# A change to a kernel

A Trainium2 kernel in Tile for eight cores. Each change is traced through the code before it is run; then its result is given, and at the end why.

## The inputs

From the reference program:

~~~python
D_MODEL = 1024
BATCH = 1
SEQ = 512
DEPTH = 2
N_MEM = 256
RMS_EPS = 1e-6
N_SUBNORMS = 6
ML_HEADS = 4
ML_QK_DIM = D_MODEL // 2 // ML_HEADS
ML_V_DIM = D_MODEL // ML_HEADS
ML_CHUNK = 64
ML_GATE_CAP = 15.0
ML_IN_WIDTH = 2 * ML_HEADS * ML_QK_DIM + 2 * D_MODEL + 2 * ML_HEADS
SB_HEADS = 16
SB_HEAD_DIM = D_MODEL // SB_HEADS
SB_BLOCK = 128
XA_HEADS = 4
XA_HEAD_DIM = D_MODEL // XA_HEADS
D_FF = -(-8 * D_MODEL // (3 * 256)) * 256
N_ML_LAYERS = (DEPTH + 1) // 2
N_SB_LAYERS = DEPTH // 2
kernel_name = "hybrid_mlstm_stickbreak_memxattn_trunk"
_drawn_inputs = setup_float32
def setup_float32(seed: int = 0) -> dict:
    key = jax.random.key(0)
    ks = jax.random.split(key, 16)
    def w(k, shape, fan_in):
        return jax.random.normal(k, shape, jnp.float32) * (fan_in ** -0.5)
    x = jax.random.normal(ks[0], (BATCH, SEQ, D_MODEL), jnp.float32)
    mem = jax.random.normal(ks[1], (BATCH, N_MEM, D_MODEL), jnp.float32)
    mem_norm_gain = 1.0 + 0.02 * jax.random.normal(ks[2], (D_MODEL,), jnp.float32)
    norm_gains = 1.0 + 0.02 * jax.random.normal(ks[3], (DEPTH, N_SUBNORMS, D_MODEL), jnp.float32)
    ml_w_in = w(ks[4], (N_ML_LAYERS, D_MODEL, ML_IN_WIDTH), D_MODEL)
    kb1, kb2 = jax.random.split(ks[5])
    b_in = 0.01 * jax.random.normal(kb1, (N_ML_LAYERS, ML_HEADS), jnp.float32)
    b_f = jnp.linspace(3.0, 6.0, ML_HEADS)[None, :] + 0.01 * jax.random.normal(kb2, (N_ML_LAYERS, ML_HEADS), jnp.float32)
    ml_b_gate = jnp.concatenate([b_in, b_f], axis=-1)
    ml_head_gain = 1.0 + 0.02 * jax.random.normal(ks[6], (N_ML_LAYERS, D_MODEL), jnp.float32)
    ml_w_out = w(ks[7], (N_ML_LAYERS, D_MODEL, D_MODEL), D_MODEL)
    sb_w_qkv = w(ks[8], (N_SB_LAYERS, D_MODEL, 3 * D_MODEL), D_MODEL)
    sb_w_out = w(ks[9], (N_SB_LAYERS, D_MODEL, D_MODEL), D_MODEL)
    xa_w_q = w(ks[10], (DEPTH, D_MODEL, D_MODEL), D_MODEL)
    xa_w_kv = w(ks[11], (DEPTH, D_MODEL, 2 * D_MODEL), D_MODEL)
    xa_w_o = w(ks[12], (DEPTH, D_MODEL, D_MODEL), D_MODEL)
    ffn_w_gate_up = w(ks[13], (DEPTH, D_MODEL, 2 * D_FF), D_MODEL)
    ffn_w_down = w(ks[14], (DEPTH, D_FF, D_MODEL), D_FF)
    return {"x": x, "mem": mem, "mem_norm_gain": mem_norm_gain, "norm_gains": norm_gains,
            "ml_w_in": ml_w_in, "ml_b_gate": ml_b_gate, "ml_head_gain": ml_head_gain, "ml_w_out": ml_w_out,
            "sb_w_qkv": sb_w_qkv, "sb_w_out": sb_w_out,
            "xa_w_q": xa_w_q, "xa_w_kv": xa_w_kv, "xa_w_o": xa_w_o,
            "ffn_w_gate_up": ffn_w_gate_up, "ffn_w_down": ffn_w_down}
def setup_float32(seed=0):
    import zlib
    import numpy as np
    out = dict(_drawn_inputs(seed))
    spreads = {}
    factors = {}
    for name, (base, spread) in spreads.items():
        noise = np.random.default_rng([zlib.crc32(name.encode()), seed]).standard_normal(out[name].shape)
        drawn = base * np.exp(spread * noise) if base else spread * noise
        out[name] = __import__('jax').numpy.asarray(drawn.astype(out[name].dtype))
    for name, factor in factors.items():
        out[name] = (out[name] * factor).astype(out[name].dtype)
    return out
def setup_inputs():
    return {k: jnp.asarray(v).astype(jnp.bfloat16) for k, v in setup_float32(0).items()}
~~~

## The kernel

This version passes the check below. Parts that the changes do not touch are left out, as marked.

~~~python
from concourse import mybir
import concourse.bass as bass
BF = mybir.dt.bfloat16
F32 = mybir.dt.float32
AF = mybir.ActivationFunctionType
ALU = mybir.AluOpType
AX = mybir.AxisListType
G8 = [list(range(8))]
EPS = 1e-6
NEG = -1.0e30
LNEXP = "natural_log_exp_and_others"
EXPTANH = "exp_and_others"
H4 = ("core_a", "core_b")
ALL = ("core_a", "core_b", "hbm")
def input_shard_spec():
    return {
        "mem": (None, "hbm", None),
        "xa_w_q": (None, None, H4),
        "xa_w_o": (None, H4, None),
        "ffn_w_down": (None, ALL, None),
        "ml_head_gain": (None, ALL),
    }
def kernel(tc, ins, outs):
    nc = tc.nc
    with (
        tc.sbuf_pool(name="const", bufs=1) as cp,
        tc.sbuf_pool(name="wt", bufs=1) as wp,
        tc.sbuf_pool(name="act", bufs=1) as ap,
        tc.psum_pool(name="ps", bufs=8) as pp,
    ):
        with tc.manual_schedule():
            body(tc, nc, ins, outs, cp, wp, ap, pp)
def body(tc, nc, ins, outs, cp, wp, ap, pp):
    uid = [0]
    gate = [None]
    def load(out, in_):
        d = nc.sync.dma_start(out=out, in_=in_)
        if gate[0] is not None:
            tc.add_manual_dep(
                d.ins,
                gate[0].ins.name,
                mybir.DependencyInfo(mybir.DependencyClass.Sync, mybir.DependencyReason.DATA),
                reason="load after",
            )
            gate[0] = None
        return d
    def ps(shape, dt=F32):
        uid[0] += 1
        return pp.tile(shape, dt, name=f"ps{uid[0]}", tag="ps")
    def sb(shape, dt=BF, name="t", tag=None, bufs=None, pool=None):
        uid[0] += 1
        kw = {}
        if tag is not None:
            kw["tag"] = tag
        if bufs is not None:
            kw["bufs"] = bufs
        return (pool or ap).tile(shape, dt, name=f"{name}{uid[0]}", **kw)
    V, S, T, G = nc.vector, nc.scalar, nc.tensor, nc.gpsimd
    sync = nc.sync
    xt = sb([128, 4, 1024], BF, "xt", tag="hg", bufs=2)
    for i in range(4):
        load(out=xt[:, i, :], in_=ins["x"][0][128 * i : 128 * i + 128, :])
    pid = sync.partition_id()
    hid = pid // 2
    vpid = V.partition_id()
    vh = vpid // 2
    def kview(a):
        return a.rearrange("(k p) n -> p k n", p=128)
    grow = sb([105, 128], BF, "grow", pool=cp)
    S.dma_start(out=grow[0:96, :], in_=ins["norm_gains"][:, :, :].rearrange("l i (k p) -> (l i k) p", p=128))
    S.dma_start(out=grow[96:104, :], in_=ins["mem_norm_gain"][:].rearrange("(k p) -> k p", p=128))
    S.dma_start(out=grow[104:105, :], in_=ins["ml_head_gain"][:, :])
    bg = sb([1, 8], BF, "bg", pool=cp)
    S.dma_start(out=bg[:], in_=ins["ml_b_gate"][:, :])
    S.preload_act_table_set(LNEXP)
    wml = sb([128, 8, 520], BF, "wml", pool=wp, tag="win")
    win = ins["ml_w_in"][0]
    load(out=wml[:, :, 128:136], in_=kview(win[:, 3072:3080]))
    load(out=wml[:, :, 0:128], in_=kview(win[:, bass.ds(pid * 128 + 1024, 128)]))
    load(out=wml[:, :, 264:392], in_=kview(win[:, bass.ds(hid * 128 + 512, 128)]))
    load(out=wml[:, :, 136:264], in_=kview(win[:, bass.ds(hid * 128, 128)]))
    load(out=wml[:, :, 392:520], in_=kview(win[:, bass.ds(pid * 128 + 2048, 128)]))
    memt = sb([128, 1024], BF, "memt", pool=cp)
    load(out=memt[:], in_=ins["mem"][0])
    wxa = []
    def load_xa(l):
        w = sb([128, 8, 768], BF, "wxa", pool=wp, tag="A", bufs=1)
        load(out=w[:, :, 0:256], in_=kview(ins["xa_w_kv"][l][:, bass.ds(hid * 256, 256)]))
        load(out=w[:, :, 256:512], in_=kview(ins["xa_w_q"][l]))
        load(out=w[:, :, 512:768], in_=kview(ins["xa_w_kv"][l][:, bass.ds(hid * 256 + 1024, 256)]))
        wo = sb([128, 2, 1024], BF, "wxo", pool=wp, tag="wxo", bufs=2)
        load(out=wo[:], in_=ins["xa_w_o"][l].rearrange("(d p) n -> p d n", p=128))
        wxa.append((w, wo))
    def load_out(name):
        w = sb([128, 8, 1024], BF, "wout", pool=wp, tag="wout", bufs=1)
        for q in range(4):
            load(out=w[:, 2 * q : 2 * q + 2, :], in_=kview(ins[name][0])[:, 2 * q : 2 * q + 2, :])
        return w
    ffw = []
    def load_gu(l):
        wgu = sb([128, 8, 704], BF, "wgu", pool=wp, tag="wgu", bufs=1)
        g = ins["ffn_w_gate_up"][l]
        for kk in range(2):
            for c in range(2):
                load(
                    out=wgu[:, 4 * kk : 4 * kk + 4, 352 * c : 352 * c + 352],
                    in_=kview(g[512 * kk : 512 * kk + 512, bass.ds(pid * 352 + 2816 * c, 352)]),
                )
        ffw.append([wgu, None])
    def load_dn(l):
        wdn = sb([128, 3, 1024], BF, "wdn", pool=wp, tag="wdn", bufs=1)
        d = ins["ffn_w_down"][l]
        load(out=wdn[:, 0:2, :], in_=kview(d[0:256, :]))
        load(out=wdn[0:96, 2, :], in_=d[256:352, :])
        ffw[l][1] = wdn
    load_xa(0)
    xo = sb([64, 1024], BF, "xo", pool=cp)
    load(out=xo[:], in_=ins["x"][0][bass.ds(pid * 64, 64), :])
    wout0 = load_out("ml_w_out")
    def load_sb():
        wsb = sb([128, 8, 384], BF, "wsb", pool=wp, tag="win")
        for j in range(3):
            load(out=wsb[:, :, 128 * j : 128 * j + 128], in_=kview(ins["sb_w_qkv"][0][:, bass.ds(pid * 128 + 1024 * j, 128)]))
        return wsb
    def tri(dt, cmp, base, pat, cm, fill, init, name):
        t = sb([128, 128], dt, name, pool=cp)
        G.memset(t[:], init)
        G.affine_select(out=t[:], in_=t[:], compare_op=cmp, fill=fill, base=base, pattern=[[pat, 128]], channel_multiplier=cm)
        return t
    def const(shape, dt, v, name):
        t = sb(shape, dt, name, pool=cp)
        V.memset(t[:], v)
        return t
    zc = const([128, 1], F32, 0.0, "zc")
    epsc = const([128, 1], F32, EPS, "epsc")
    ident = tri(BF, ALU.not_equal, 0, -1, 1, 1.0, 0.0, "ident")
    triU = tri(F32, ALU.is_ge, 0, 1, -1, 0.0, 1.0, "triU")
    identf = tri(F32, ALU.not_equal, 0, -1, 1, 1.0, 0.0, "identf")
    maskM = tri(BF, ALU.is_ge, 0, 1, -1, NEG, 0.0, "maskM")
# ... lines 140 to 146 left out
    onec = const([128, 1], F32, 1.0, "onec")
    n15 = const([128, 1], F32, -15.0, "n15")
    prowb = const([1, 128], BF, 1.0, "prowb")
    nrow = const([1, 128], F32, -1.0, "nrow")
    pn = const([33, 128], F32, 0.0, "pn")
    V.memset(pn[0:1, :], -1.0)
    V.memset(pn[32:33, :], 1.0)
    asw = const([128, 4, 33], F32, 0.0, "asw")
    Rw = sb([33, 512], F32, "Rw", tag="th", bufs=2)
    V.memset(Rw[:], 0.0)
    onesf = const([128, 128], F32, 1.0, "onesf")
    o1024 = const([128, 128], BF, 1.0 / 1024, "o1024")
    ones = const([128, 128], BF, 1.0, "ones")
    o256 = const([128, 128], BF, 1.0 / 256, "o256")
    nones = const([128, 128], BF, -1.0, "nones")
    def act(out, in_, f, scale=1.0, bias=None, accum=None):
        kw = {}
        if accum is not None:
            kw["accum_out"] = accum
        return S.activation(out, in_, f, bias=(zc[: in_.shape[0], :] if bias is None else bias), scale=scale, **kw)
    def rstd_of(out, ss, scale):
        tmp = sb(list(out.shape), F32, "lnv", tag=f"lnv{'_'.join(map(str, out.shape))}", bufs=2)
        act(tmp[:], ss, AF.Ln, scale=scale, bias=epsc[: out.shape[0], :])
        act(out, tmp[:], AF.Exp, scale=-0.5)
    mm = T.matmul
    def warm(n):
        if n <= 0:
            return
        p = ps([128, 512])
        for _ in range(n):
            mm(p[:], lhsT=ident[:], rhs=ident[:].unsqueeze(1).broadcast_to([128, 4, 128]), start=True, stop=True)
    def s8(t):
        return t.rearrange("p (s f) -> p s f", s=8)
    def fl(t):
        return t.rearrange("p a b c -> p a (b c)")
    def coll(*dsts):
        return tc.collective(replica_groups=G8, shared_outs=list(dsts), sems=len(dsts))
    def a2a(cc, i, dst, src):
        inc = cc.remote_dma_broadcast_einops(dst, src, remote_sem=cc.sems[i], rearrange="R p S f -> S p R f")
        cc.wait_inc(cc.sems[i], inc, acquire=[dst])
    def ag(cc, i, dst, src):
        inc = cc.remote_dma_broadcast_einops(dst, src, remote_sem=cc.sems[i], repeat="R p f -> S p R f")
        cc.wait_inc(cc.sems[i], inc, acquire=[dst])
    warm(4)
    ssx = sb([128, 4], F32, "ssx")
    rsx = sb([128, 4], F32, "rsx")
    lnx = sb([128, 4], F32, "lnx")
    hT = sb([128, 8, 512], BF, "hT", tag="hg", bufs=2)
    gps = ps([128, 105], BF)
    T.transpose(gps[:], grow[:], ident[0:105, 0:105])
    GT = sb([128, 105], F32, "GT", pool=cp)
    V.tensor_copy(GT[:], gps[:])
    def gain(l, i):
        return GT[:, (l * 6 + i) * 8 : (l * 6 + i) * 8 + 8]
    def gb(l, i, n, k0=0, nk=8):
        return gain(l, i)[:, k0 : k0 + nk].unsqueeze(2).broadcast_to([128, nk, n])
    for i in range(4):
        junk = sb([128, 1024], BF, "junk", tag="junk", bufs=1)
        act(junk[:], xt[:, i, :], AF.Square, accum=ssx[:, i : i + 1])
        tp = ps([128, 8, 128], BF)
        for k in range(8):
            T.transpose(tp[:, k, :], xt[:, i, 128 * k : 128 * k + 128], ident[:])
        V.tensor_tensor(hT[:, :, 128 * i : 128 * i + 128], tp[:], gb(0, 0, 128), ALU.mult)
        warm(2)
    bps = ps([128, 8])
    mm(bps[:], lhsT=prowb[:], rhs=bg[:], start=True, stop=True)
    bsel = sb([128, 2], F32, "bsel")
    V.tensor_copy(bsel[:, 0:1], bps[:, bass.ds(vh, 1)])
    V.tensor_copy(bsel[:, 1:2], bps[:, bass.ds(vh + 4, 1)])
    act(lnx[:], ssx[:], AF.Ln, scale=1.0 / 1024, bias=epsc[:])
    act(rsx[:], lnx[:], AF.Exp, scale=-0.5)
    rsb = sb([128, 4], BF, "rsb")
    V.tensor_copy(rsb[:], rsx[:])
    Vt = sb([128, 4, 128], BF, "Vt")
    gall = sb([128, 4, 2], F32, "gall")
    for i in range(4):
        vp = ps([128, 136])
        for k in range(8):
            mm(vp[:], lhsT=hT[:, k, 128 * i : 128 * i + 128], rhs=wml[:, k, 0:136], start=(k == 0), stop=(k == 7))
        rs = rsx[:, i : i + 1]
        V.scalar_tensor_tensor(gall[:, i, 0:1], vp[:, bass.ds(vh + 128, 1)], rs, bsel[:, 0:1], ALU.mult, ALU.add)
        V.scalar_tensor_tensor(gall[:, i, 1:2], vp[:, bass.ds(vh + 132, 1)], rs, bsel[:, 1:2], ALU.mult, ALU.add)
        S.mul(Vt[:, i, :], vp[:, 0:128], rs)
    qT = sb([128, 512], BF, "qT", tag="c512", bufs=4)
    kT = sb([128, 512], BF, "kT", tag="c512", bufs=4)
    og = sb([128, 512], BF, "og", tag="c512", bufs=4)
    def proj(c0):
        p = ps([128, 512])
        for k in range(8):
            mm(p[:], lhsT=wml[:, k, c0 : c0 + 128], rhs=hT[:, k, :], start=(k == 0), stop=(k == 7))
        return p
    V.tensor_scalar(gall[:], gall[:], 600.0, None, ALU.min)
    ge = sb([128, 4, 2], F32, "ge")
    act(ge[:], gall[:], AF.Exp, scale=2.0 / 15)
    V.tensor_scalar(ge[:], ge[:], 1.0, None, ALU.add)
    rc = sb([128, 4, 2], F32, "rcg")
    V.reciprocal(rc[:], ge[:])
    ef = sb([128, 4], F32, "ef")
    act(ef[:], rc[:, :, 1], AF.Exp, scale=30.0, bias=n15[:])
    ig = sb([128, 4], F32, "ig")
    V.tensor_scalar(ig[:], rc[:, :, 0], -30.0, 15.0, ALU.mult, ALU.add)
    lfn = sb([128, 4], F32, "lfn")
    act(lfn[:], ef[:], AF.Ln, bias=onec[:])
    rbp = ps([128, 512])
    for i in range(4):
        mm(rbp[:, 128 * i : 128 * i + 128], lhsT=rsb[:, i : i + 1].broadcast_to([128, 128]), rhs=ident[:], start=True, stop=True)
    rb = sb([128, 512], BF, "rb", tag="c512", bufs=4)
    S.copy(rb[:], rbp[:])
    memn = sb([128, 1024], BF, "memn", tag="Bloc", bufs=1)
    ssm = sb([128, 1], F32, "ssm")
    junk = sb([128, 1024], BF, "junk", tag="junk", bufs=1)
    act(junk[:], memt[:], AF.Square, accum=ssm[:])
    rsm = sb([128, 1], F32, "rsm")
    rstd_of(rsm[:], ssm[:], 1.0 / 1024)
    kp = proj(264)
    V.tensor_copy(kT[:], kp[:])
    cf = ps([128, 4])
    mm(cf[:], lhsT=triU[:], rhs=lfn[:], start=True, stop=False)
    mm(cf[:, 1:4], lhsT=onesf[:], rhs=lfn[:, 0:3], start=False, stop=False)
    mm(cf[:, 2:4], lhsT=onesf[:], rhs=lfn[:, 0:2], start=False, stop=False)
    mm(cf[:, 3:4], lhsT=onesf[:], rhs=lfn[:, 0:1], start=False, stop=True)
    V.tensor_tensor(asw[:, :, 0], ig[:], cf[:], ALU.add)
    V.tensor_copy(asw[:, :, 32], cf[:])
    V.tensor_scalar(memn[:], memt[:], rsm[:], None, ALU.mult)
    qp = ps([128, 512])
    def qproj(a, b):
        for k in range(a, b):
            mm(qp[:], lhsT=wml[:, k, 136:264], rhs=hT[:, k, :], start=(k == 0), stop=(k == 7))
    qproj(0, 3)
    arow = ps([33, 512])
    for i in range(4):
        mm(arow[:, 128 * i : 128 * i + 128], lhsT=asw[:, i, :], rhs=identf[:], start=True, stop=True)
    V.tensor_tensor_scan(Rw[0:1, :], arow[0:1, :], zc[0:1, :].broadcast_to([1, 512]), 0.0, ALU.max, ALU.max)
    S.copy(Rw[32:33, :], arow[32:33, :])
    asb = sb([128, 4], F32, "asb")
    V.scalar_tensor_tensor(asb[:], lnx[:], -0.5, asw[:, :, 0], ALU.mult, ALU.add)
    qproj(3, 8)
    V.scalar_tensor_tensor(qT[:], qp[:], 128.0 ** -0.5, rb[:], ALU.mult, ALU.mult)
    Mb = ps([128, 512])
    mm(Mb[:], lhsT=nrow[:], rhs=Rw[0:1, :], start=True, stop=True)
    sps = []
    s0 = ps([128, 512])
    s1 = ps([128, 512])
    s2 = ps([128, 512])
    for j, (t, o) in enumerate(((s0, 0), (s1, 0), (s2, 0), (s2, 256))):
        w = 512 - 128 * j
        mm(t[:, o : o + w], lhsT=kT[:, 128 * j : 128 * j + 128], rhs=qT[:, 128 * j : 512], start=True, stop=True, skip_group_check=True)
        sps.append(t[:, o : o + w])
    Ds = [sb([128, 512 - 128 * j], BF, "DT", tag=f"w{512 - 128 * j}", bufs=4) for j in range(4)]
    for j in range(3):
        act(Ds[j][:, 128:], Mb[:, 128 * j + 128 : 512], AF.Exp, bias=asb[:, j : j + 1])
    op = ps([128, 512])
    for k in range(8):
        if k == 4:
            for i in range(4):
                mm(Mb[:, 128 * i : 128 * i + 128], lhsT=ident[:], rhs=maskM[:], start=False, stop=(i == 3), skip_group_check=True)
        mm(op[:], lhsT=wml[:, k, 392:520], rhs=hT[:, k, :], start=(k == 0), stop=(k == 7))
    nmb = ps([128, 512])
    mm(nmb[:], lhsT=pn[:], rhs=Rw[:], start=True, stop=True)
    PTm = []
    for j in range(4):
        w = 512 - 128 * j
        act(Ds[j][:, 0:128], Mb[:, 128 * j : 128 * j + 128], AF.Exp, bias=asb[:, j : j + 1])
        PTm.append(sb([128, w], BF, "PTm", tag=f"w{w}", bufs=4))
    def ptm(j):
        V.tensor_tensor(PTm[j][:], sps[j], Ds[j][:], ALU.mult)
    memT = sb([128, 8, 128], BF, "memT", pool=cp)
    def mem_T(hf):
        tp = ps([128, 4, 128], BF)
        for k in range(4):
            T.transpose(tp[:, k, :], memn[:, 512 * hf + 128 * k : 512 * hf + 128 * k + 128], ident[:])
        V.tensor_tensor(
            memT[:, 4 * hf : 4 * hf + 4, :], tp[:], GT[:, 96 + 4 * hf : 100 + 4 * hf].unsqueeze(2).broadcast_to([128, 4, 128]), ALU.mult
        )
    AB = {}
    def xa_kv(l, c0, sc):
        w = wxa[l][0]
        t = sb([128, 2, 128], BF, "kvT", tag="kvT", bufs=2)
        p = ps([128, 2, 128])
        for d in range(2):
            for k in range(8):
                mm(p[:, d, :], lhsT=w[:, k, c0 + 128 * d : c0 + 128 * d + 128], rhs=memT[:, k, :], start=(k == 0), stop=(k == 7))
        V.tensor_scalar(t[:], p[:], sc, None, ALU.mult)
        return t
    def xa_A(l):
        w = wxa[l][0]
        KT = xa_kv(l, 0, 1.0 / 16)
        yield
        wqT = sb([128, 2, 1024], BF, "wqT", tag="wqT", bufs=1)
        for d in range(2):
            tp = ps([128, 1024], BF)
            for k in range(8):
                T.transpose(tp[:, 128 * k : 128 * k + 128], w[:, k, 256 + 128 * d : 384 + 128 * d], ident[:])
            V.tensor_copy(wqT[:, d, 0:512], tp[:, 0:512])
            S.copy(wqT[:, d, 512:1024], tp[:, 512:1024])
            yield
        Aloc = sb([128, 8, 128], BF, "Aloc", tag="Aloc", bufs=1)
        AB["A", l] = Aloc
        pa = []
        for hf in range(2):
            p = ps([128, 4, 128])
            for k in range(4):
                for d in range(2):
                    mm(p[:, k, :], lhsT=wqT[:, d, 512 * hf + 128 * k : 512 * hf + 128 * k + 128], rhs=KT[:, d, :], start=(d == 0), stop=(d == 1))
            pa.append(p)
        yield
        for hf in range(2):
            V.tensor_tensor(
                Aloc[:, 4 * hf : 4 * hf + 4, :], pa[hf][:], gain(l, 2)[:, 4 * hf : 4 * hf + 4].unsqueeze(2).broadcast_to([128, 4, 128]), ALU.mult
            )
        yield
    def xa_B(l):
        wo = wxa[l][1]
        VT = xa_kv(l, 512, 1.0)
        yield
        Bloc = sb([128, 1024], BF, "Bloc", tag="Bloc", bufs=1)
        for hf in range(2):
            p = ps([128, 512])
            for d in range(2):
                mm(p[:], lhsT=VT[:, d, :], rhs=wo[:, d, 512 * hf : 512 * hf + 512], start=(d == 0), stop=(d == 1))
            if hf == 0:
                S.copy(Bloc[:, 512 * hf : 512 * hf + 512], p[:])
            else:
                AB["Bi", l] = V.tensor_copy(Bloc[:, 512 * hf : 512 * hf + 512], p[:])
        AB["B", l] = Bloc
        yield
    def xa_bufs(l):
        AB["AA", l] = sb([128, 8, 1024], BF, "Aall", pool=wp, tag="Aall", bufs=1)
        AB["BB", l] = sb([128, 8, 1024], BF, "Ball", pool=wp, tag="Ball", bufs=1)
    def send_A(cc, i, l):
        ag(cc, i, AB["AA", l][:], AB["A", l][:].rearrange("p k m -> p (k m)"))
    def send_B(cc, i, l):
        ag(cc, i, AB["BB", l][:], AB["B", l][:])
    def run(*gens):
        for g in gens:
            for _ in g:
                pass
    xa_bufs(0)
    fA, fB = xa_A(0), xa_B(0)
    mem_T(0)
    mem_T(1)
    ptm(0)
    ptm(1)
    oc = sb([128, 512], BF, "oc", tag="c512", bufs=4)
    V.tensor_tensor(oc[:], op[:], rb[:], ALU.mult)
    V.tensor_scalar(oc[:], oc[:], -60.0, None, ALU.max)
    ptm(2)
    ptm(3)
    V.tensor_scalar(nmb[:], nmb[:], 34.0, None, ALU.min)
    oe = sb([128, 512], F32, "oe", tag="th", bufs=2)
    act(oe[:], oc[:], AF.Exp, scale=-1.0)
    act(oe[:], oe[:], AF.Ln, bias=onec[:])
    act(og[:], oe[:], AF.Exp, scale=-1.0)
    den = ps([128, 512])
    for j in range(4):
        mm(den[:, 128 * j : 512], lhsT=ones[:], rhs=PTm[j][:], start=(j == 0), stop=(j == 3))
    num = ps([128, 512])
    for j in range(4):
        mm(num[:, 128 * j : 512], lhsT=Vt[:, j, :], rhs=PTm[j][:], start=(j == 0), stop=(j == 3))
    snd = sb([128, 8, 3, 64], BF, "msnd", tag="fsnd", bufs=1)
    dab = sb([128, 512], BF, "dab", tag="c512", bufs=4)
    emb = sb([128, 512], BF, "emb", tag="c512", bufs=4)
    act(dab[:], den[:], AF.Abs)
    act(emb[:], nmb[:], AF.Exp)
    V.tensor_copy(snd[:, :, 1, :], s8(num[:]))
    V.scalar_tensor_tensor(snd[:, :, 0, :], s8(num[:]), GT[:, 104:105], s8(og[:]), ALU.mult, ALU.mult)
    V.tensor_tensor(snd[:, :, 2, :], s8(emb[:]), s8(dab[:]), ALU.max)
    rcv = sb([128, 8, 3, 64], BF, "mrcv", tag="aT", bufs=1)
    with coll(fl(rcv[:]), AB["AA", 0][:], AB["BB", 0][:]) as cc:
        a2a(cc, 0, fl(rcv[:]), fl(snd[:]))
        run(fA)
        send_A(cc, 1, 0)
        run(fB)
        send_B(cc, 2, 0)
    gate[0] = AB["Bi", 0]
    load_gu(0)
    xT0p = ps([128, 512], BF)
    for k in range(8):
        T.transpose(xT0p[:, 64 * k : 64 * k + 64], xo[:, 128 * k : 128 * k + 128], ident[0:64, 0:64])
    xT = sb([128, 8, 64], BF, "xT", tag="xT", bufs=2)
    V.tensor_copy(xT[:], s8(xT0p[:]))
    GGs = {}
    def gg(l, i, l2, i2):
        if (l, i) not in GGs:
            t = sb([128, 8], F32, "gg", pool=cp)
            V.tensor_tensor(t[:], gain(l, i), gain(l2, i2), ALU.mult)
            GGs[l, i] = t
        return GGs[l, i]
    def bc8(t, f0, nf):
        return t[:, f0 : f0 + nf].unsqueeze(2).broadcast_to([128, nf, 64])
    PIECES = ((0, 4), (4, 2), (6, 2))
    class Post:
        def __init__(self, xT, l, i, nxt=None):
            self.xT, self.l, self.i, self.nxt = xT, l, i, nxt
            self.p = ps([128, 64])
            self.yg = sb([128, 8, 64], BF, "yg", tag="yg", bufs=1)
            self.g = gain(l, i)
            self.pend = []
            self.n = 0
            if nxt is not None:
                self.G = gg(l, i, *nxt)
                self.xg = sb([128, 8, 64], BF, "xg", tag="xg", bufs=1)
                V.tensor_tensor(self.xg[:], xT[:], gb(*nxt, 64), ALU.mult)
                self.ygg = sb([128, 8, 64], BF, "ygg", tag="ygg", bufs=1)
        def piece(self, y, f0, nf):
            sq = sb([128, nf, 64], BF, "sq", tag=f"sq{nf}", bufs=2)
            act(sq[:], y, AF.Square)
            c = slice(f0, f0 + nf)
            if self.nxt is not None:
                V.tensor_tensor(self.ygg[:, c, :], y, bc8(self.G, f0, nf), ALU.mult)
            V.tensor_tensor(self.yg[:, c, :], y, bc8(self.g, f0, nf), ALU.mult)
            self.pend.append((sq, nf))
        def stats(self):
            for sq, nf in self.pend:
                for k in range(nf):
                    mm(self.p[:], lhsT=o1024[:], rhs=sq[:, k, :], start=(self.n == 0), stop=(self.n == 7))
                    self.n += 1
            self.pend = []
        def end(self, wm=0, parts=((0, 4), (4, 4))):
            if self.nxt is not None:
                parts = HP
            self.stats()
            if callable(wm):
                wm()
            else:
                warm(wm)
            r = sb([128, 64], BF, "rr", tag="rr", bufs=2)
            rstd_of(r[:], self.p[:], 1.0)
            def rb(n):
                return r[:].unsqueeze(1).broadcast_to([128, n, 64])
            self.h = None
            if self.nxt is not None:
                self.h = sb([128, 8, 64], BF, "hl", tag="hl", bufs=1)
                t = sb([128, 8, 64], BF, "tt", tag="tt", bufs=2)
                for f0, nf in parts:
                    V.tensor_tensor(t[:, f0 : f0 + nf, :], self.ygg[:, f0 : f0 + nf, :], rb(nf), ALU.mult)
                for f0, nf in parts:
                    self.hi = V.tensor_tensor(self.h[:, f0 : f0 + nf, :], self.xg[:, f0 : f0 + nf, :], t[:, f0 : f0 + nf, :], ALU.add)
                parts = ((0, 8),)
            xn = sb([128, 8, 64], BF, "xT", tag="xT", bufs=2)
            t = sb([128, 8, 64], BF, "tt", tag="tt", bufs=2)
            for f0, nf in parts:
                V.tensor_tensor(t[:, f0 : f0 + nf, :], self.yg[:, f0 : f0 + nf, :], rb(nf), ALU.mult)
            for f0, nf in parts:
                V.tensor_tensor(xn[:, f0 : f0 + nf, :], self.xT[:, f0 : f0 + nf, :], t[:, f0 : f0 + nf, :], ALU.add)
            self.x = xn
            return xn
    def gemm64(w, rhs, po):
        for n, (f0, nf) in enumerate(PIECES):
            y = ps([128, nf, 64])
            for f in range(nf):
                F = f0 + f
                for m, r in enumerate((0, 1, 4, 5, 2, 3, 6, 7)):
                    mm(y[:, f, :], lhsT=w[:, r, 128 * F : 128 * F + 128], rhs=rhs(r), start=(m == 0), stop=(m == 7))
            if n:
                po.stats()
            po.piece(y[:], f0, nf)
    HP = ((0, 2), (2, 2), (4, 4))
    def gather(po, l, i, fill=None):
        xT = po.x
        h01 = sb([128, 2, 8, 2, 64], BF, "hg", tag="hg", bufs=2)
# ... lines 508 to 523 left out
        def hk(k):
            q = 0 if k < 2 else 1 if k < 4 else 2
            return hg[q][:, :, k - HP[q][0], :]
        return hk, rg
    def xattn(xT, l):
        A, B = AB["AA", l], AB["BB", l]
        sq = sb([128, 8, 64], BF, "sqx", tag="sqx", bufs=1)
        V.tensor_tensor(sq[:], xT[:], xT[:], ALU.mult)
        sps = []
        for h in range(2):
            sp = ps([128, 256])
            for k in range(8):
                for hf in range(2):
                    mm(
                        sp[64 * hf : 64 * hf + 64, :],
                        lhsT=xT[:, k, :],
                        rhs=A[:, 4 * hf + 2 * h : 4 * hf + 2 * h + 2, 128 * k : 128 * k + 128],
                        start=(k == 0),
                        stop=(k == 7),
                        tile_position=(0, 64 * hf),
                    )
            sps.append(sp)
            if h == 0:
                st = ps([128, 2])
                for hf in range(2):
                    for k in range(8):
                        mm(st[64 * hf : 64 * hf + 64, 0:1], lhsT=sq[:, k, :], rhs=o1024[:, 0:1], start=(k == 0), stop=(k == 7), tile_position=(0, 64 * hf))
                r = sb([128, 1], F32, "xr", tag="xr", bufs=2)
                rstd_of(r[:], st[:, 0:1], 1.0)
        PT = sb([128, 4, 128], BF, "PT", tag="PT", bufs=1)
        Ps, dgs = [], []
        for h in range(2):
            sp = sps[h]
            mx = sb([128, 1], F32, "mx", tag="mx", bufs=2)
            V.tensor_reduce(mx[:], sp[:], AX.X, ALU.max, negate=True)
            V.tensor_scalar(mx[:], mx[:], r[:], None, ALU.mult)
            P = sb([128, 256], BF, "P", tag="P", bufs=2)
            sm = sb([128, 1], F32, "sm", tag="sm", bufs=2)
            act(P[:], sp[:], AF.Exp, scale=r[:], bias=mx[:], accum=sm[:])
            Ps.append((P, sm))
        for h in range(2):
            P, sm = Ps[h]
            rc = sb([128, 1], F32, "rc", tag="rc", bufs=2)
            dg = sb([128, 128], BF, "dg", tag="dg", bufs=2)
            V.reciprocal(rc[:], sm[:])
            V.tensor_scalar(dg[:], ident[:], rc[:], None, ALU.mult)
            dgs.append(dg)
        po = Post(xT, l, 3, (l, 4))
        warm(4)
        tps = []
        for h in range(2):
            tp = ps([128, 2, 128])
            for c in range(2):
                mm(tp[:, c, :], lhsT=Ps[h][0][:, 128 * c : 128 * c + 128], rhs=dgs[h][:], start=True, stop=True)
            if h == 0:
                S.copy(PT[:, 0:2, :], tp[:])
            else:
                V.tensor_copy(PT[:, 2:4, :], tp[:])
        gemm64(B, lambda R: PT[:, R % 4, 64 * (R // 4) : 64 * (R // 4) + 64], po)
        po.end(6)
        return po
    def ffn(po0, l, fill=None, tail=None, loads=None, nxt=None, wm=0):
        hk, rg = gather(po0, l, 4, fill)
        po = Post(po0.x, l, 5, nxt)
        S.preload_act_table_set(EXPTANH)
        wgu, wdn = ffw[l]
        aT = sb([128, 3, 512], BF, "aT", tag="aT", bufs=1)
        rgf = rg[:].rearrange("p s t -> p (s t)")
        GU = []
        def gu(i, p, c0, k0, nk=4):
            n = 128 if i < 2 else 96
            for k in range(k0, k0 + nk):
                mm(p[0:n, :], lhsT=wgu[:, k, c0 + 128 * i : c0 + 128 * i + n], rhs=hk(k), start=(k == 0), stop=(k == 7))
        for i in range(3):
            n = 128 if i < 2 else 96
            gp, up = ps([128, 512]), ps([128, 512])
            if i == 0:
                for k0, nk in HP:
                    gu(i, gp, 0, k0, nk)
                    gu(i, up, 352, k0, nk)
            else:
                gu(i, gp, 0, 0)
                gu(i, gp, 0, 4)
# ... lines 607 to 620 left out
        PF = ((0, 2), (2, 2), (4, 2), (6, 1), (7, 1))
# ... lines 622 to 626 left out
        with coll(*[fl(t[:]) for t in rcvs]) as cc:
            for q, (f0, nf) in enumerate(PF):
                snd = sb([128, 8, nf, 64], BF, "fsnd", tag=f"fsnd{nf}", bufs=2)
                for f in range(nf):
                    F = f0 + f
# ... lines 632 to 638 left out
                    V.tensor_copy(snd[:, 0:4, f, :], s8(p[:])[:, 0:4, :])
                    S.copy(snd[:, 4:8, f, :], s8(p[:])[:, 4:8, :])
                a2a(cc, q, fl(rcvs[q][:]), fl(snd[:]))
        if tail is not None:
            tail()
        for q, (f0, nf) in enumerate(PF):
            y = ps([128, nf, 64])
            for R in range(8):
                mm(y[:], lhsT=ident[:], rhs=rcvs[q][:, R, :, :], start=(R == 0), stop=(R == 7))
            po.piece(y[:], f0, nf)
        po.end(wm, ((0, 2), (2, 2), (4, 2), (6, 2)))
        return po
    def finish(xT):
        fo = sb([64, 4, 8, 256], BF, "fo", pool=wp, tag="wout", bufs=1)
        dst = outs[0][0].rearrange("(r t) d -> t r d", t=64)
        with coll(*[fo[:, q, :, :] for q in range(4)]) as cc:
            for q in range(4):
                fp = ps([64, 256], BF)
                for k in range(2):
                    T.transpose(fp[:, 128 * k : 128 * k + 128], xT[:, 2 * q + k, :], ident[:])
                fin = sb([64, 256], BF, "fin", tag="fin", bufs=4)
                if q % 2 == 0:
                    V.tensor_copy(fin[:], fp[:])
                else:
                    S.copy(fin[:], fp[:])
                ag(cc, q, fo[:, q, :, :], fin[:])
        for q in range(4):
            (sync if q % 2 == 0 else nc.scalar).dma_start(out=dst[:, :, 256 * q : 256 * q + 256], in_=fo[:, q, :, :])
    zsq = sb([128, 4, 64], BF, "zsq")
    act(zsq[:], rcv[:, 0:8:2, 2, :], AF.Square, scale=EPS ** 0.5)
    usq = sb([128, 8, 64], BF, "usq")
    V.tensor_tensor(usq[:], rcv[:, :, 1, :], rcv[:, :, 1, :], ALU.mult)
    hs = ps([128, 4, 64])
    mm(hs[:], lhsT=ident[:], rhs=zsq[:], start=True, stop=False)
    mm(hs[:], lhsT=o256[:], rhs=usq[:, 0:8:2, :], start=False, stop=False)
    mm(hs[:], lhsT=o256[:], rhs=usq[:, 1:8:2, :], start=False, stop=True)
    lnh = sb([128, 4, 64], F32, "lnh")
    act(lnh[:], hs[:], AF.Ln)
    rh = sb([128, 4, 64], BF, "rh")
    act(rh[:], lnh[:], AF.Exp, scale=-0.5)
    hN = sb([128, 8, 64], BF, "hN")
    for e in range(2):
        V.tensor_tensor(hN[:, e:8:2, :], rcv[:, e:8:2, 0, :], rh[:], ALU.mult)
    po = Post(xT, 0, 1)
    gemm64(wout0, lambda r: hN[:, r, :], po)
    po = xattn(po.end(4), 0)
    fA, fB = xa_A(1), xa_B(1)
    def loads0(first):
        gate[0] = first
        w = load_sb()
        load_xa(1)
        late.append(w)
    def fill1():
        next(fA)
        next(fA)
        next(fA)
    late = []
    gate[0] = po.hi
    load_dn(0)
    po = ffn(po, 0, None, None, loads0, (1, 0), fill1)
    wsb = late[0]
    hk, rg = gather(po, 1, 0)
    po = Post(po.x, 1, 1)
    xa_bufs(1)
    S.preload_act_table(AF.Softplus)
    rgf = rg[:].rearrange("p s t -> p (s t)")
    qs = sb([128, 512], BF, "qs", tag="c512", bufs=4)
    ks = sb([128, 512], BF, "ks", tag="c512", bufs=4)
    vs = sb([128, 4, 128], BF, "vs")
    qk = [ps([128, 512]), ps([128, 512])]
# ... lines 709 to 723 left out
    def vproj(i):
        p = ps([128, 128])
        for k in range(8):
            for e in range(2):
                mm(p[64 * e : 64 * e + 64, :], lhsT=hk(k)[:, 2 * i + e, :], rhs=wsb[:, k, 256:384], start=(k == 0), stop=(k == 7), tile_position=(0, 64 * e))
        V.tensor_scalar(vs[:, i, :], p[:], rcs[:, i : i + 1], None, ALU.mult)
# ... lines 730 to 737 left out
    W = (512, 384, 384)
    SP, AT = {}, {}
    def zj(t, j):
        return t[:, 256:384] if j == 3 else t[:, 0 : 512 - 128 * j]
# ... lines 742 to 750 left out
    def spj(h, j):
        return zj(SP[h, min(j, 2)], j)
    def accum(h):
        for b in (2, 1, 0):
            for j in ((0,), (1,), (3, 2))[b]:
                zz = zj(Zb[h, b], j)
                for i in range(3, j, -1):
                    mm(zz[:, 128 * (i - j) :], lhsT=nones[:], rhs=spj(h, i), start=False, stop=False, skip_group_check=True)
                mm(zz, lhsT=ntri[:], rhs=spj(h, j), start=False, stop=True, skip_group_check=True)
            a = sb([128, W[b]], BF, "AT", tag=("w512", "w384", "w384b")[b], bufs=4)
            act(a[:], Zb[h, b][:, 0 : W[b]], AF.Exp)
            AT[h, b] = a
# ... lines 763 to 785 left out
    po = xattn(po.end(4), 1)
    po = ffn(po, 1)
    xT = po.x
    finish(xT)
~~~

## The check

Each version is built for the chip and then run in the instruction-level simulator with its race detector on. The run must end, and the outputs must be finite and agree with the reference within bounds. A version can fail by a data race, a semaphore race, a deadlock, NaN or inf, wrong values, a read of memory that it has not written, or a refusal by the build. The simulator fills memory that was never written with NaN and refuses most reads of bytes that still belong to an earlier tile. Tile gives a tile its slot at its first write; tiles of one tag take their slots in the order in which the code first writes them, while other ready work may be reordered; a deadlock over slots is found when the kernel is built.

## Change 1, to the kernel above

~~~diff
--- before.py
+++ after.py
@@ -8,6 +8,7 @@
 G8 = [list(range(8))]
 EPS = 1e-6
 NEG = -1.0e30
+CAP = 5.0e14
 LNEXP = "natural_log_exp_and_others"
 EXPTANH = "exp_and_others"
 H4 = ("core_a", "core_b")
@@ -57,6 +58,8 @@
         return (pool or ap).tile(shape, dt, name=f"{name}{uid[0]}", **kw)
     V, S, T, G = nc.vector, nc.scalar, nc.tensor, nc.gpsimd
     sync = nc.sync
+    grow = sb([96, 128], BF, "grow", pool=cp)
+    load(out=grow[:], in_=ins["norm_gains"][:, :, :].rearrange("l i (k p) -> (l i k) p", p=128))
     xt = sb([128, 4, 1024], BF, "xt", tag="hg", bufs=2)
     for i in range(4):
         load(out=xt[:, i, :], in_=ins["x"][0][128 * i : 128 * i + 128, :])
@@ -66,20 +69,19 @@
     vh = vpid // 2
     def kview(a):
         return a.rearrange("(k p) n -> p k n", p=128)
-    grow = sb([105, 128], BF, "grow", pool=cp)
-    S.dma_start(out=grow[0:96, :], in_=ins["norm_gains"][:, :, :].rearrange("l i (k p) -> (l i k) p", p=128))
-    S.dma_start(out=grow[96:104, :], in_=ins["mem_norm_gain"][:].rearrange("(k p) -> k p", p=128))
-    S.dma_start(out=grow[104:105, :], in_=ins["ml_head_gain"][:, :])
+    S.preload_act_table_set(LNEXP)
+    grow2 = sb([9, 128], BF, "grow2", pool=cp)
     bg = sb([1, 8], BF, "bg", pool=cp)
-    S.dma_start(out=bg[:], in_=ins["ml_b_gate"][:, :])
-    S.preload_act_table_set(LNEXP)
     wml = sb([128, 8, 520], BF, "wml", pool=wp, tag="win")
     win = ins["ml_w_in"][0]
     load(out=wml[:, :, 128:136], in_=kview(win[:, 3072:3080]))
     load(out=wml[:, :, 0:128], in_=kview(win[:, bass.ds(pid * 128 + 1024, 128)]))
+    load(out=bg[:], in_=ins["ml_b_gate"][:, :])
     load(out=wml[:, :, 264:392], in_=kview(win[:, bass.ds(hid * 128 + 512, 128)]))
     load(out=wml[:, :, 136:264], in_=kview(win[:, bass.ds(hid * 128, 128)]))
     load(out=wml[:, :, 392:520], in_=kview(win[:, bass.ds(pid * 128 + 2048, 128)]))
+    load(out=grow2[0:8, :], in_=ins["mem_norm_gain"][:].rearrange("(k p) -> k p", p=128))
+    load(out=grow2[8:9, :], in_=ins["ml_head_gain"][:, :])
     memt = sb([128, 1024], BF, "memt", pool=cp)
     load(out=memt[:], in_=ins["mem"][0])
     wxa = []
@@ -192,10 +194,11 @@
     rsx = sb([128, 4], F32, "rsx")
     lnx = sb([128, 4], F32, "lnx")
     hT = sb([128, 8, 512], BF, "hT", tag="hg", bufs=2)
-    gps = ps([128, 105], BF)
-    T.transpose(gps[:], grow[:], ident[0:105, 0:105])
-    GT = sb([128, 105], F32, "GT", pool=cp)
+    gps = ps([128, 96], BF)
+    T.transpose(gps[:], grow[:], ident[0:96, 0:96])
+    GT = sb([128, 96], F32, "GT", pool=cp)
     V.tensor_copy(GT[:], gps[:])
+    G2 = sb([128, 9], F32, "G2", pool=cp)
     def gain(l, i):
         return GT[:, (l * 6 + i) * 8 : (l * 6 + i) * 8 + 8]
     def gb(l, i, n, k0=0, nk=8):
@@ -235,88 +238,13 @@
         for k in range(8):
             mm(p[:], lhsT=wml[:, k, c0 : c0 + 128], rhs=hT[:, k, :], start=(k == 0), stop=(k == 7))
         return p
-    V.tensor_scalar(gall[:], gall[:], 600.0, None, ALU.min)
-    ge = sb([128, 4, 2], F32, "ge")
-    act(ge[:], gall[:], AF.Exp, scale=2.0 / 15)
-    V.tensor_scalar(ge[:], ge[:], 1.0, None, ALU.add)
-    rc = sb([128, 4, 2], F32, "rcg")
-    V.reciprocal(rc[:], ge[:])
-    ef = sb([128, 4], F32, "ef")
-    act(ef[:], rc[:, :, 1], AF.Exp, scale=30.0, bias=n15[:])
-    ig = sb([128, 4], F32, "ig")
-    V.tensor_scalar(ig[:], rc[:, :, 0], -30.0, 15.0, ALU.mult, ALU.add)
-    lfn = sb([128, 4], F32, "lfn")
-    act(lfn[:], ef[:], AF.Ln, bias=onec[:])
-    rbp = ps([128, 512])
-    for i in range(4):
-        mm(rbp[:, 128 * i : 128 * i + 128], lhsT=rsb[:, i : i + 1].broadcast_to([128, 128]), rhs=ident[:], start=True, stop=True)
-    rb = sb([128, 512], BF, "rb", tag="c512", bufs=4)
-    S.copy(rb[:], rbp[:])
-    memn = sb([128, 1024], BF, "memn", tag="Bloc", bufs=1)
-    ssm = sb([128, 1], F32, "ssm")
-    junk = sb([128, 1024], BF, "junk", tag="junk", bufs=1)
-    act(junk[:], memt[:], AF.Square, accum=ssm[:])
-    rsm = sb([128, 1], F32, "rsm")
-    rstd_of(rsm[:], ssm[:], 1.0 / 1024)
-    kp = proj(264)
-    V.tensor_copy(kT[:], kp[:])
-    cf = ps([128, 4])
-    mm(cf[:], lhsT=triU[:], rhs=lfn[:], start=True, stop=False)
-    mm(cf[:, 1:4], lhsT=onesf[:], rhs=lfn[:, 0:3], start=False, stop=False)
-    mm(cf[:, 2:4], lhsT=onesf[:], rhs=lfn[:, 0:2], start=False, stop=False)
-    mm(cf[:, 3:4], lhsT=onesf[:], rhs=lfn[:, 0:1], start=False, stop=True)
-    V.tensor_tensor(asw[:, :, 0], ig[:], cf[:], ALU.add)
-    V.tensor_copy(asw[:, :, 32], cf[:])
-    V.tensor_scalar(memn[:], memt[:], rsm[:], None, ALU.mult)
-    qp = ps([128, 512])
-    def qproj(a, b):
-        for k in range(a, b):
-            mm(qp[:], lhsT=wml[:, k, 136:264], rhs=hT[:, k, :], start=(k == 0), stop=(k == 7))
-    qproj(0, 3)
-    arow = ps([33, 512])
-    for i in range(4):
-        mm(arow[:, 128 * i : 128 * i + 128], lhsT=asw[:, i, :], rhs=identf[:], start=True, stop=True)
-    V.tensor_tensor_scan(Rw[0:1, :], arow[0:1, :], zc[0:1, :].broadcast_to([1, 512]), 0.0, ALU.max, ALU.max)
-    S.copy(Rw[32:33, :], arow[32:33, :])
-    asb = sb([128, 4], F32, "asb")
-    V.scalar_tensor_tensor(asb[:], lnx[:], -0.5, asw[:, :, 0], ALU.mult, ALU.add)
-    qproj(3, 8)
-    V.scalar_tensor_tensor(qT[:], qp[:], 128.0 ** -0.5, rb[:], ALU.mult, ALU.mult)
-    Mb = ps([128, 512])
-    mm(Mb[:], lhsT=nrow[:], rhs=Rw[0:1, :], start=True, stop=True)
-    sps = []
-    s0 = ps([128, 512])
-    s1 = ps([128, 512])
-    s2 = ps([128, 512])
-    for j, (t, o) in enumerate(((s0, 0), (s1, 0), (s2, 0), (s2, 256))):
-        w = 512 - 128 * j
-        mm(t[:, o : o + w], lhsT=kT[:, 128 * j : 128 * j + 128], rhs=qT[:, 128 * j : 512], start=True, stop=True, skip_group_check=True)
-        sps.append(t[:, o : o + w])
-    Ds = [sb([128, 512 - 128 * j], BF, "DT", tag=f"w{512 - 128 * j}", bufs=4) for j in range(4)]
-    for j in range(3):
-        act(Ds[j][:, 128:], Mb[:, 128 * j + 128 : 512], AF.Exp, bias=asb[:, j : j + 1])
-    op = ps([128, 512])
-    for k in range(8):
-        if k == 4:
-            for i in range(4):
-                mm(Mb[:, 128 * i : 128 * i + 128], lhsT=ident[:], rhs=maskM[:], start=False, stop=(i == 3), skip_group_check=True)
-        mm(op[:], lhsT=wml[:, k, 392:520], rhs=hT[:, k, :], start=(k == 0), stop=(k == 7))
-    nmb = ps([128, 512])
-    mm(nmb[:], lhsT=pn[:], rhs=Rw[:], start=True, stop=True)
-    PTm = []
-    for j in range(4):
-        w = 512 - 128 * j
-        act(Ds[j][:, 0:128], Mb[:, 128 * j : 128 * j + 128], AF.Exp, bias=asb[:, j : j + 1])
-        PTm.append(sb([128, w], BF, "PTm", tag=f"w{w}", bufs=4))
-    def ptm(j):
-        V.tensor_tensor(PTm[j][:], sps[j], Ds[j][:], ALU.mult)
     memT = sb([128, 8, 128], BF, "memT", pool=cp)
     def mem_T(hf):
         tp = ps([128, 4, 128], BF)
         for k in range(4):
             T.transpose(tp[:, k, :], memn[:, 512 * hf + 128 * k : 512 * hf + 128 * k + 128], ident[:])
         V.tensor_tensor(
-            memT[:, 4 * hf : 4 * hf + 4, :], tp[:], GT[:, 96 + 4 * hf : 100 + 4 * hf].unsqueeze(2).broadcast_to([128, 4, 128]), ALU.mult
+            memT[:, 4 * hf : 4 * hf + 4, :], tp[:], G2[:, 4 * hf : 4 * hf + 4].unsqueeze(2).broadcast_to([128, 4, 128]), ALU.mult
         )
     AB = {}
     def xa_kv(l, c0, sc):
@@ -381,10 +309,88 @@
         for g in gens:
             for _ in g:
                 pass
+    V.tensor_scalar(gall[:], gall[:], 600.0, None, ALU.min)
+    ge = sb([128, 4, 2], F32, "ge")
+    act(ge[:], gall[:], AF.Exp, scale=2.0 / 15)
+    V.tensor_scalar(ge[:], ge[:], 1.0, None, ALU.add)
+    rc = sb([128, 4, 2], F32, "rcg")
+    V.reciprocal(rc[:], ge[:])
+    ef = sb([128, 4], F32, "ef")
+    act(ef[:], rc[:, :, 1], AF.Exp, scale=30.0, bias=n15[:])
+    ig = sb([128, 4], F32, "ig")
+    V.tensor_scalar(ig[:], rc[:, :, 0], -30.0, 15.0, ALU.mult, ALU.add)
+    lfn = sb([128, 4], F32, "lfn")
+    act(lfn[:], ef[:], AF.Ln, bias=onec[:])
+    rbp = ps([128, 512])
+    for i in range(4):
+        mm(rbp[:, 128 * i : 128 * i + 128], lhsT=rsb[:, i : i + 1].broadcast_to([128, 128]), rhs=ident[:], start=True, stop=True)
+    rb = sb([128, 512], BF, "rb", tag="c512", bufs=4)
+    S.copy(rb[:], rbp[:])
+    gps2 = ps([128, 9], BF)
+    T.transpose(gps2[:], grow2[:], ident[0:9, 0:9])
+    V.tensor_copy(G2[:], gps2[:])
+    memn = sb([128, 1024], BF, "memn", tag="Bloc", bufs=1)
+    ssm = sb([128, 1], F32, "ssm")
+    junk = sb([128, 1024], BF, "junk", tag="junk", bufs=1)
+    act(junk[:], memt[:], AF.Square, accum=ssm[:])
+    rsm = sb([128, 1], F32, "rsm")
+    rstd_of(rsm[:], ssm[:], 1.0 / 1024)
+    kp = proj(264)
+    V.tensor_copy(kT[:], kp[:])
+    cf = ps([128, 4])
+    mm(cf[:], lhsT=triU[:], rhs=lfn[:], start=True, stop=False)
+    mm(cf[:, 1:4], lhsT=onesf[:], rhs=lfn[:, 0:3], start=False, stop=False)
+    mm(cf[:, 2:4], lhsT=onesf[:], rhs=lfn[:, 0:2], start=False, stop=False)
+    mm(cf[:, 3:4], lhsT=onesf[:], rhs=lfn[:, 0:1], start=False, stop=True)
+    V.tensor_tensor(asw[:, :, 0], ig[:], cf[:], ALU.add)
+    V.tensor_copy(asw[:, :, 32], cf[:])
+    V.tensor_scalar(memn[:], memt[:], rsm[:], None, ALU.mult)
+    qp = ps([128, 512])
+    def qproj(a, b):
+        for k in range(a, b):
+            mm(qp[:], lhsT=wml[:, k, 136:264], rhs=hT[:, k, :], start=(k == 0), stop=(k == 7))
+    qproj(0, 3)
+    arow = ps([33, 512])
+    for i in range(4):
+        mm(arow[:, 128 * i : 128 * i + 128], lhsT=asw[:, i, :], rhs=identf[:], start=True, stop=True)
+    V.tensor_tensor_scan(Rw[0:1, :], arow[0:1, :], zc[0:1, :].broadcast_to([1, 512]), 0.0, ALU.max, ALU.max)
+    S.copy(Rw[32:33, :], arow[32:33, :])
+    asb = sb([128, 4], F32, "asb")
+    V.scalar_tensor_tensor(asb[:], lnx[:], -0.5, asw[:, :, 0], ALU.mult, ALU.add)
+    qproj(3, 8)
+    V.scalar_tensor_tensor(qT[:], qp[:], 128.0 ** -0.5, rb[:], ALU.mult, ALU.mult)
+    Mb = ps([128, 512])
+    mm(Mb[:], lhsT=nrow[:], rhs=Rw[0:1, :], start=True, stop=True)
+    sps = []
+    s0 = ps([128, 512])
+    s1 = ps([128, 512])
+    s2 = ps([128, 512])
+    for j, (t, o) in enumerate(((s0, 0), (s1, 0), (s2, 0), (s2, 256))):
+        w = 512 - 128 * j
+        mm(t[:, o : o + w], lhsT=kT[:, 128 * j : 128 * j + 128], rhs=qT[:, 128 * j : 512], start=True, stop=True, skip_group_check=True)
+        sps.append(t[:, o : o + w])
+    Ds = [sb([128, 512 - 128 * j], BF, "DT", tag=f"w{512 - 128 * j}", bufs=4) for j in range(4)]
+    for j in range(3):
+        act(Ds[j][:, 128:], Mb[:, 128 * j + 128 : 512], AF.Exp, bias=asb[:, j : j + 1])
     xa_bufs(0)
     fA, fB = xa_A(0), xa_B(0)
     mem_T(0)
     mem_T(1)
+    op = ps([128, 512])
+    for k in range(8):
+        if k == 4:
+            for i in range(4):
+                mm(Mb[:, 128 * i : 128 * i + 128], lhsT=ident[:], rhs=maskM[:], start=False, stop=(i == 3), skip_group_check=True)
+        mm(op[:], lhsT=wml[:, k, 392:520], rhs=hT[:, k, :], start=(k == 0), stop=(k == 7))
+    nmb = ps([128, 512])
+    mm(nmb[:], lhsT=pn[:], rhs=Rw[:], start=True, stop=True)
+    PTm = []
+    for j in range(4):
+        w = 512 - 128 * j
+        act(Ds[j][:, 0:128], Mb[:, 128 * j : 128 * j + 128], AF.Exp, bias=asb[:, j : j + 1])
+        PTm.append(sb([128, w], BF, "PTm", tag=f"w{w}", bufs=4))
+    def ptm(j):
+        V.tensor_tensor(PTm[j][:], sps[j], Ds[j][:], ALU.mult)
     ptm(0)
     ptm(1)
     oc = sb([128, 512], BF, "oc", tag="c512", bufs=4)
@@ -392,7 +398,6 @@
     V.tensor_scalar(oc[:], oc[:], -60.0, None, ALU.max)
     ptm(2)
     ptm(3)
-    V.tensor_scalar(nmb[:], nmb[:], 34.0, None, ALU.min)
     oe = sb([128, 512], F32, "oe", tag="th", bufs=2)
     act(oe[:], oc[:], AF.Exp, scale=-1.0)
     act(oe[:], oe[:], AF.Ln, bias=onec[:])
@@ -409,13 +414,29 @@
     act(dab[:], den[:], AF.Abs)
     act(emb[:], nmb[:], AF.Exp)
     V.tensor_copy(snd[:, :, 1, :], s8(num[:]))
-    V.scalar_tensor_tensor(snd[:, :, 0, :], s8(num[:]), GT[:, 104:105], s8(og[:]), ALU.mult, ALU.mult)
-    V.tensor_tensor(snd[:, :, 2, :], s8(emb[:]), s8(dab[:]), ALU.max)
+    V.scalar_tensor_tensor(snd[:, :, 0, :], s8(num[:]), G2[:, 8:9], s8(og[:]), ALU.mult, ALU.mult)
+    V.scalar_tensor_tensor(snd[:, :, 2, :], s8(emb[:]), CAP, s8(dab[:]), ALU.min, ALU.max)
     rcv = sb([128, 8, 3, 64], BF, "mrcv", tag="aT", bufs=1)
     with coll(fl(rcv[:]), AB["AA", 0][:], AB["BB", 0][:]) as cc:
         a2a(cc, 0, fl(rcv[:]), fl(snd[:]))
         run(fA)
         send_A(cc, 1, 0)
+        zsq = sb([128, 4, 64], BF, "zsq")
+        act(zsq[:], rcv[:, 0:8:2, 2, :], AF.Square, scale=EPS ** 0.5)
+        usq = sb([128, 8, 64], BF, "usq")
+        V.tensor_tensor(usq[:], rcv[:, :, 1, :], rcv[:, :, 1, :], ALU.mult)
+        hs = ps([128, 4, 64])
+        mm(hs[:], lhsT=ident[:], rhs=zsq[:], start=True, stop=False)
+        mm(hs[:], lhsT=o256[:], rhs=usq[:, 0:8:2, :], start=False, stop=False)
+        mm(hs[:], lhsT=o256[:], rhs=usq[:, 1:8:2, :], start=False, stop=True)
+        lnh = sb([128, 4, 64], F32, "lnh")
+        act(lnh[:], hs[:], AF.Ln)
+        rh = sb([128, 4, 64], BF, "rh")
+        act(rh[:], lnh[:], AF.Exp, scale=-0.5)
+        next(fB)
+        hN = sb([128, 8, 64], BF, "hN")
+        for e in range(2):
+            V.tensor_tensor(hN[:, e:8:2, :], rcv[:, e:8:2, 0, :], rh[:], ALU.mult)
         run(fB)
         send_B(cc, 2, 0)
     gate[0] = AB["Bi", 0]
@@ -449,7 +470,7 @@
                 V.tensor_tensor(self.xg[:], xT[:], gb(*nxt, 64), ALU.mult)
                 self.ygg = sb([128, 8, 64], BF, "ygg", tag="ygg", bufs=1)
         def piece(self, y, f0, nf):
-            sq = sb([128, nf, 64], BF, "sq", tag=f"sq{nf}", bufs=2)
+            sq = sb([128, nf, 64], BF, "sq", tag=f"sq{nf}", bufs=1 if nf == 4 else 2)
             act(sq[:], y, AF.Square)
             c = slice(f0, f0 + nf)
             if self.nxt is not None:
@@ -568,7 +589,6 @@
             V.reciprocal(rc[:], sm[:])
             V.tensor_scalar(dg[:], ident[:], rc[:], None, ALU.mult)
             dgs.append(dg)
-        po = Post(xT, l, 3, (l, 4))
         warm(4)
         tps = []
         for h in range(2):
@@ -579,6 +599,7 @@
                 S.copy(PT[:, 0:2, :], tp[:])
             else:
                 V.tensor_copy(PT[:, 2:4, :], tp[:])
+        po = Post(xT, l, 3, (l, 4))
         gemm64(B, lambda R: PT[:, R % 4, 64 * (R // 4) : 64 * (R // 4) + 64], po)
         po.end(6)
         return po
@@ -664,21 +685,6 @@
                 ag(cc, q, fo[:, q, :, :], fin[:])
         for q in range(4):
             (sync if q % 2 == 0 else nc.scalar).dma_start(out=dst[:, :, 256 * q : 256 * q + 256], in_=fo[:, q, :, :])
-    zsq = sb([128, 4, 64], BF, "zsq")
-    act(zsq[:], rcv[:, 0:8:2, 2, :], AF.Square, scale=EPS ** 0.5)
-    usq = sb([128, 8, 64], BF, "usq")
-    V.tensor_tensor(usq[:], rcv[:, :, 1, :], rcv[:, :, 1, :], ALU.mult)
-    hs = ps([128, 4, 64])
-    mm(hs[:], lhsT=ident[:], rhs=zsq[:], start=True, stop=False)
-    mm(hs[:], lhsT=o256[:], rhs=usq[:, 0:8:2, :], start=False, stop=False)
-    mm(hs[:], lhsT=o256[:], rhs=usq[:, 1:8:2, :], start=False, stop=True)
-    lnh = sb([128, 4, 64], F32, "lnh")
-    act(lnh[:], hs[:], AF.Ln)
-    rh = sb([128, 4, 64], BF, "rh")
-    act(rh[:], lnh[:], AF.Exp, scale=-0.5)
-    hN = sb([128, 8, 64], BF, "hN")
-    for e in range(2):
-        V.tensor_tensor(hN[:, e:8:2, :], rcv[:, e:8:2, 0, :], rh[:], ALU.mult)
     po = Post(xT, 0, 1)
     gemm64(wout0, lambda r: hN[:, r, :], po)
     po = xattn(po.end(4), 0)
~~~

### Trace

1. Hunks in order.
 - `CAP = 5.0e14`: new constant.
 - `grow` becomes [96,128], loaded on the sync queue before `xt`.
 - `grow2` [9,128] and `bg` move from the scalar queue to sync loads; `S.preload_act_table_set(LNEXP)` moves up.
 - `gps`/`GT` shrink to 96 columns; new `G2` [128,9] F32.
 - The gate block, projections, scores and the first `Ds` exponentials move below the helper definitions; `gps2` is added after `rb`.
 - `mem_T` reads `G2`.
 - `op`, the mask matmuls, `nmb`, `PTm` and `ptm` move after `mem_T(1)`.
 - The in-place `nmb` min is dropped; `snd[:, :, 2, :]` becomes a min/max with `CAP`.
 - `zsq`..`hN` move inside the collective; `next(fB)` is added.
 - `sq4` goes to one buffer.
 - `Post` in `xattn` moves after the `PT` copies.

2. Loads. `load` adds a dependency only if `gate[0]` is set, and it is None there. `grow` has 2·6·8 = 96 rows, filled whole. `grow2[0:8]` takes 1024/128 = 8 rows, and `grow2[8:9]` takes the `ml_head_gain` shard, 1024/8 = 128 values: one row. All 9 rows are written before `T.transpose(gps2[:], grow2[:], ident[0:9, 0:9])`. DMA has no partition-start quadrant limit stated; the former version wrote row 104 likewise. `bg` is loaded before `bps` reads it. Each reader gets its semaphore from Tile.

3. `gps2`: a transpose of bf16 [9,128] gives [128,9] in bf16. Nine is an odd count. The Trainium skill's PSUM page says a transpose of 2-byte elements writes two slots as one 4-byte word, and a last slot without a partner is paired with zero; so element 9 is zeroed. Does that hurt? The tile is padded to one bank and only columns 0:9 are read. The old `gps` had 105 columns, odd as well. Elements 0..8 start on a 4-byte boundary and land at their own addresses.

4. `G2`: written by `V.tensor_copy(G2[:], gps2[:])` before `mem_T(0)` in program order. `mem_T` reads `G2[:, 0:4]` and `G2[:, 4:8]`, formerly 96:100 and 100:104. Column 8 is the former 104. GT columns above 95 have no printed reader left: `gain(1,5)` ends at 96.

5. Names under the move. `memT` and `mem_T` are defined before `memn` exists, but the closure reads `memn` at call time, after its assignment in `body`. `xa_A(0)` is a generator and starts only at `run(fA)`. `ident`, `triU`, `onesf`, `zc` are written earlier. `proj` stays above. `ptm` is defined before `ptm(0)`; `PTm` is complete then.

6. PSUM ring, one tag, 8 slots. Count from `rbp`: rbp 1, gps2 2, kp 3, cf 4, qp 5, arow 6, Mb 7, s0 8, s1 9, s2 10, mem_T tiles 11 and 12, op 13, nmb 14, den 15, num 16. Is there a cycle? Live while waiting: s0, s1, s2 until the `ptm` calls, Mb until the last diagonal exponentials. Tile 11 needs a free slot, and rbp, gps2, kp have readers already issued. The readers of qp (5) and arow (6) precede op. Mb's last readers are the `Ds[j][:, 0:128]` exponentials, which precede den; s0's last reader is `ptm(0)`, also before. s1 and s2 are read by `ptm(1)` to `ptm(3)`, also before the next tiles in `fA`. No later write blocks an earlier one.

7. Mb accumulates: `start=True, stop=True`, read by the exponentials of columns 128:, then masked with `start=False`. The mem_T transposes now fall between. Do they clear Mb's written-bits? They clear only their own bank, and two live tiles never share a bank. So the mask adds onto −M. The exponentials read the unmasked off-diagonal part first in both orders; Tile orders write after read on the tile.

8. Dropped min. Before: `nmb` min 34, then exp; e^34 = 5.83e14, now exp unbounded and min 5e14 afterwards. Can exp overflow? `emb` is bf16, written from PSUM fp32; the exponent is `nmb` = cumulative −M plus cf. `pn` gives Rw[32] − Rw[0], where Rw[0] ≥ 0 by the scan from 0, and Rw[32] = sum of `lfn`. `lfn` = ln(1+e^{30·rc−15}); with forget bias 3..6 the capped gate gives about 0.05 down to 0.003 per token, and Rw[0] dominates by max(ig+cf). So nmb = cf − max(0, running max(ig+cf)) ≤ −ig at the token itself, and ig lies within ±15. Hence nmb ≤ 15, apart from rounding, and exp ≤ 3.3e6: neither limit binds. If cf were large, running max covers it. No inf.

9. The square: `zsq` = (z·1e-3)²; with z ≤ 5e14 that is 2.5e23, finite. The new `scalar_tensor_tensor` has immediate CAP, inputs `emb` and `dab` both SBUF full-partition tiles, output bf16: legal and same quadrant. (emb min CAP) max dab matches the formula.

10. Collective. The moved reads of `rcv` now sit inside the `with`, after `a2a(cc, 0, ...)`, which issues `cc.wait_inc(cc.sems[0], inc, acquire=[dst])` with dst being rcv. Does the read come after the wait? `acquire=[dst]` registers the arrival as the producer of rcv, and the read is written after it. In the old version A and B's sends followed in the block with no consumer inside; nothing printed limits consumers to outside the block. Could peers block? The rcv-readers on each core depend only on the a2a of all cores, whose sends precede them; `send_A` also precedes. B's send waits on work behind rcv reads on the engines, but no core's a2a needs any core's B. No cross-core cycle.

11. `next(fB)` runs `xa_kv(0,512,1.0)` to the first yield; `run(fB)` then does Bloc, sets `AB["Bi", 0]` and ends. `Bloc` shares one slot with `memn`; memn's last readers are the mem_T transposes, earlier. `kvT` has two slots: KT and VT.

12. PSUM in the block: `xa_A` uses 1+2+2 tiles, then `hs`, then VT's p, then Bloc's two; after the block comes `xT0p`. Each has its reader soon after. `hs` writes: `start=True` once with ident·zsq, then two accumulations over the same 256 columns. Its slot's former tile is num or earlier, whose readers precede. `mrcv` under tag `aT`: the next `aT` is in `ffn`, far after rcv's last read in `hN`.

13. Scalar queue: the `zsq` square waits on arrival and now stands ahead of Bloc's `S.copy`; that waits on VT, not the reverse. `act(lnh, hs)` waits on PE matmuls, which wait on zsq and usq, all earlier. The PE work behind hs, VT's matmuls, is not needed by hs. The cycle question closes on this order.

14. `gate[0] = AB["Bi", 0]` and `load_gu(0)` are unchanged. `wout0` is read later as before.

15. `sq4` one buffer: is `bufs=1` for nf=4 consistent? The tag `sq4` is used in the `piece` call with nf=4; PIECES has one 4-piece per Post, and `PF` has none. In `gemm64` the first piece's sq is consumed by `po.stats()` at n=1. The next Post's 4-piece square waits for those matmuls, already issued. No deadlock.

16. Post moved in `xattn`: `self.p` is now allocated after the two `tp` tiles, and gets its slot at first write in `stats()` regardless. xg's slot, single-buffered, is rewritten in the next Post; its former readers precede. In this layer `V.tensor_tensor(self.xg...)` merely sits after the PT copies. `gg(l,3,...)` is first written there, before `piece` reads it.

17. SBUF: GT falls 36 bytes, G2 adds 36; grow2 adds 256 bytes; sq4 saves 512. `zsq`, `usq`, `hN` are the same tiles. Growth is not positive overall.

18. Weighing. `ffn` and `gather` are partly left out, and nothing moved reaches them except `sq` tags. No step ended in a fault. The riskiest new access is the read of `rcv` inside the collective, closed by `cc.wait_inc(cc.sems[i], inc, acquire=[dst])` written before it. The forecast is a pass.

Verdict before the run: it passes the check (chance of passing: 82 in 100).

### Result

The version passed the check.

## Why change 1 passed

A near version was refused by the build:

~~~text
ValueError: Not enough space for pool "act" with 101.78125 kb per partition, max_allocated=0 in MemoryType.SB. There was 101.75 kb per partition left
Pool allocated at kernel.py:34
~~~

From that version to this one:

~~~diff
--- before.py
+++ after.py
@@ -471,5 +471,5 @@
                 self.ygg = sb([128, 8, 64], BF, "ygg", tag="ygg", bufs=1)
         def piece(self, y, f0, nf):
-            sq = sb([128, nf, 64], BF, "sq", tag=f"sq{nf}", bufs=2)
+            sq = sb([128, nf, 64], BF, "sq", tag=f"sq{nf}", bufs=1 if nf == 4 else 2)
             act(sq[:], y, AF.Square)
             c = slice(f0, f0 + nf)
~~~

The tight place was SBUF space. The build refused the near version because pool "act" wanted 101.78125 kb per partition and 101.75 kb was left: 0.03125 kb, or 32 bytes, too much.

The two versions differ only in the `bufs` of the tag `sq{nf}`. For nf = 4 the tile [128, 4, 64] in bf16 takes 4·64·2 = 512 bytes per partition, so `bufs=1 if nf == 4 else 2` gives back 512 bytes. "act" then needs 101.28125 kb and leaves 480 bytes.

The likely source of the shortage is `grow2 = sb([9, 128], BF, "grow2", pool=cp)`: 256 bytes on every partition, although it has nine rows. `GT` and `G2` together take what the 105-column `GT` took.

One slot is enough. `PIECES` has one piece of four per `Post`, and `PF` has none. The `stats()` matmuls that read that tile are written before the next `Post` squares into it, and Tile orders that reuse.

The early reads of `rcv` hold because the collective's declared count delays this core's later accesses to the buffers in `acquire=[dst]`, which include `rcv`. The rule on space comes from the message and the byte counts from the code.

On a chip. No chip run of this version is shown, and a pass in the simulator leaves that open.

The trace in hindsight. The forecast was right. Step 17 decides the space question: +256 for `grow2`, −512 for `sq4`, `GT` and `G2` level, so net −256 bytes against a version that fitted. It formed no total, and the near version's message shows that without the 512 bytes the build stops 32 bytes short. Step 15 settles the single slot.

Step 9's "with z ≤ 5e14" is not what the code gives: `ALU.min, ALU.max` caps `emb` only, and `dab` enters afterwards without a cap. Step 8's `emb` limit of about 3.3e6 recounts. The PSUM count in step 6 recounts: `op` is tile 13, `num` tile 16. Step 18 names `rcv` as the riskiest access, where space had the least margin. The pass settles its doubt on `rcv` for the simulator only.

To carry over. When a change adds a small tile to one SBUF pool of a nearly full kernel, sum the bytes per partition over all pools, counting a nine-row tile at its full row width. When a tag's `bufs` is cut to pay for it, count the tiles of that tag live at once.
